# Transformer layers with recurrent mixing, attention and top-2 routed experts

A Trainium2 kernel in raw Bass, and a series of changes to it. Each change is traced through the code, then its result is given.

The kernel keeps the activations `X` in SBUF and runs its dense layers through streamed weights, each split into a high and a low F32R part and multiplied in three passes on PE. The last layer routes each of 512 tokens to two of 16 experts, scatters token indices into 23 blocks of 128 slots, and runs one hardware loop over those blocks. In each block SP loads the expert's weights into six ring buffers, S and V split them into `wh` and `wl`, PE forms gate, up and down products in `bank[0]` to `bank[3]`, and G gathers the next block's rows, which PE transposes and S and V split into `hgh` and `hgl`. Semaphores order all of this: `split_done` and `used_done` count the twelve weight pieces of a block, and a family of per-block semaphores, each raised by 16 beforehand, is waited on through `reach`, which adds the same 16. After the loop G gathers the two expert outputs of each token, which are weighted, normalised, added to `X` and stored.

## The inputs

The reference program's inputs, by name, type and shape:

~~~text
x: float32 [1, 512, 1024]
mem: float32 [1, 256, 1024]
norm_mix_pre: float32 [2, 1024]
norm_mix_post: float32 [2, 1024]
norm_ffn_pre: float32 [2, 1024]
norm_ffn_post: float32 [2, 1024]
mem_norm: float32 [1024]
w_mem_kv: float32 [2, 1024, 512]
w_in_a: float32 [1, 1024, 1792]
conv_w: float32 [1, 4, 768]
conv_b: float32 [1, 768]
w_gate_r: float32 [1, 6, 128, 128]
b_gate_r: float32 [1, 768]
w_gate_i: float32 [1, 6, 128, 128]
b_gate_i: float32 [1, 768]
lru_lambda: float32 [1, 768]
norm_kv: float32 [1024]
w_kv_shared: float32 [1024, 512]
w_in_b: float32 [1, 1024, 1024]
sinks: float32 [1, 12]
w_out: float32 [2, 1024, 1024]
w_ffn_in: float32 [2, 1024, 5632]
w_ffn_out: float32 [2, 2816, 1024]
c_2: float32 [1, 1024]
ctx_2: float32 [1, 256, 1024]
c_ctx_2: float32 [1024]
w_ada_2: float32 [1, 1024, 6144]
b_ada_2: float32 [1, 6144]
g_pre_mix_2: float32 [1, 1024]
g_post_mix_2: float32 [1, 1024]
g_pre_ffn_2: float32 [1, 1024]
g_post_ffn_2: float32 [1, 1024]
w_in_2: float32 [1, 1024, 1536]
conv_w_2: float32 [1, 3, 512]
conv_b_2: float32 [1, 512]
w_q_2: float32 [1, 128, 4, 4]
w_k_2: float32 [1, 128, 4, 4]
w_v_2: float32 [1, 128, 4, 4]
w_if_fwd_2: float32 [1, 1536, 8]
b_if_fwd_2: float32 [1, 8]
w_if_bwd_2: float32 [1, 1536, 8]
b_if_bwd_2: float32 [1, 8]
mlstm_norm_w_2: float32 [1, 512]
mlstm_skip_2: float32 [1, 512]
w_fourier_2: float32 [1, 4, 128, 128]
w_out_2: float32 [1, 1024, 1024]
w_router_group_2: float32 [1, 1024, 4]
b_router_group_2: float32 [1, 4]
w_router_expert_2: float32 [1, 1024, 16]
b_router_expert_2: float32 [1, 16]
w_gate_2: float32 [1, 16, 1024, 512]
w_up_2: float32 [1, 16, 1024, 512]
w_down_2: float32 [1, 16, 512, 1024]
~~~

## The kernel

This version passes the check below. Parts that the changes do not touch are left out, as marked.

~~~python
from contextlib import ExitStack
import numpy as np
import concourse.bass as bass
from concourse import mybir
F32 = mybir.dt.float32
F32R = mybir.dt.float32r
U32 = mybir.dt.uint32
ALU = mybir.AluOpType
ACT = mybir.ActivationFunctionType
AX = mybir.AxisListType.X
P = 128
D = 1024
KC = D // P
T = 512
TT = T // P
TM = 256
DFF = 2816
FC = DFF // P
DH = 64
Q_HEADS, KV_HEADS, MEM_HEADS = 12, 4, 4
SCALE = DH ** -0.5
EPS = 1e-6
NEG = -1e30
LRU_C = 8.0
HALF = 1024
MH = 4
MSCALE = float(P) ** -0.5
NCH = (TM + T) // P
CTX_CH = TM // P
ROWS = 36
NE, GROUPS, PER = 16, 4, 4
DE = 512
BLOCKS = 23
class Line:
    def __init__(self, sem):
        self.sem, self.n = sem, 0
    def now(self):
        return (self, self.n)
class Queue:
    def __init__(self, eng, line):
        self.eng, self.line, self.seen = eng, line, {}
    def need(self, *tokens):
        for line, n in tokens:
            if isinstance(n, int):
                if self.seen.get(line, 0) >= n:
                    continue
                self.seen[line] = n
            self.eng.wait_ge(line.sem, n)
    def do(self, op, *args, after=(), **kw):
        self.need(*after)
        op(*args, **kw).then_inc(self.line.sem, 1)
        self.line.n += 1
        return self.line.now()
def shape_constants():
    f = np.float32
    half = DH // 4 // 2
    inv = (f(1.0) / (f(500000.0) ** (np.arange(0, DH // 4, 2, dtype=f) / f(DH // 4)))).astype(f)
    ang = (np.arange(T, dtype=f)[:, None] * inv[None, :]).astype(f).astype(np.float64)
    rope_cos, rope_sin, swap = np.ones((P, T), f), np.zeros((P, T), f), np.zeros((P, P), f)
    for p in range(P):
        r = p % DH
        if r < half:
            rope_cos[p], rope_sin[p] = np.cos(ang[:, r]), -np.sin(ang[:, r])
            swap[p + half, p] = 1
        elif r < 2 * half:
            rope_cos[p], rope_sin[p] = np.cos(ang[:, r - half]), np.sin(ang[:, r - half])
            swap[p - half, p] = 1
    q, c = np.arange(P)[:, None] + P, np.arange(2 * P)[None]
    ok = (q - c >= 0) & (q - c < P)
# ... lines 70 to 75 left out
    def emb(n):
        a = (np.arange(n, dtype=f)[:, None] * freq).astype(f).astype(np.float64)
        e = np.concatenate([np.sin(a), np.cos(a)], -1).astype(f)
        return np.ascontiguousarray(e.T.reshape(4, P, n).transpose(1, 0, 2)).reshape(P, 4 * n)
# ... lines 80 to 88 left out
    parts = {
# ... lines 90 to 94 left out
        "iota": np.tile(np.arange(32)[None], (P, 1)), "token": s + P * np.arange(TT)[None],
# ... lines 96 to 103 left out
def program(nc, I, out):
    const_host, where, _ = shape_constants()
    V, S, G, PE, SP = nc.vector, nc.scalar, nc.gpsimd, nc.tensor, nc.sync
    top = ExitStack()
    with top:
        def sbuf(name, shape, dt=F32, ctx=top):
            return ctx.enter_context(nc.sbuf_tensor(name, shape, dt))
        def line(name):
            return Line(top.enter_context(nc.semaphore(name)))
# ... lines 113 to 118 left out
        bank = [top.enter_context(nc.psum_tensor(f"bank{i}", [P, 512], F32)) for i in range(8)]
# ... lines 120 to 122 left out
        X = sbuf("X", [P, KC, T])
        XH, XL = sbuf("XH", [P, KC, T], F32R), sbuf("XL", [P, KC, T], F32R)
# ... lines 125 to 130 left out
        def const(name):
            at, n = where[name]
            return con[:, at:at + n]
        ident = const("ident")
        def join():
            for q in engines:
                q.need(vec.line.now(), act.line.now(), pool.line.now(), pe.line.now(),
                       evac_act.now(), evac_vec.now(), used_done.now(), split_done.now())
        def load(queue, ln, dst, src, after=()):
            queue.need(*after)
            queue.eng.dma_start(dst, src).then_inc(ln.sem, 16)
            ln.n += 16
            return ln.now()
        g_count = [0]
        def three_pass(out_ap, w_h, w_l, x_h, x_l, first, last):
            PE.matmul(out_ap, w_h, x_h, start=first, stop=False, skip_group_check=True)
            PE.matmul(out_ap, w_h, x_l, start=False, stop=False, skip_group_check=True)
            return PE.matmul(out_ap, w_l, x_h, start=False, stop=last, skip_group_check=True)
        def split(g, s, value, slot=None, used=None):
            slot = s if slot is None else slot
            S.wait_ge(landed[slot].sem, value)
            S.wait_ge(used_done.sem, max(g - 1, 0) if used is None else used)
            S.activation(wh[:, s, :], ring[slot][:, :], ACT.Copy).then_inc(high_done.sem, 1)
            V.wait_ge(high_done.sem, g + 1)
            V.tensor_tensor(wl[:, s, :], ring[slot][:, :], wh[:, s, :].bitcast(F32),
                            ALU.subtract).then_inc(split_done.sem, 1)
        def stream(units, src, products, evacuate=None, marks=(0, 0), banks=(0, 1)):
            g0 = g_count[0]
            base = [ln.n for ln in landed]
            for b in banks:
                pe.need(*bank_free[b])
# ... lines 162 to 170 left out
            if units > 1:
                all_engines = [x.eng.engine for x in (vec, act, pe, sp)]
                with nc.Fori(1, units, 1, engines=all_engines) as i:
                    for s in range(2):
# ... lines 175 to 203 left out
        def columns_src(w, width=P, base=0):
            v = w.rearrange("(k p) n -> p k n", p=P)
            def src(i, s):
                return (v[:, :, bass.ds(i * (2 * P) + (base + s * P), P)],
                        lambda r: r.rearrange("p (k n) -> p k n", k=KC))
            return src
        def rows_src(w):
            v = w.rearrange("(k p) n -> p k n", p=P)
            def src(i, s):
                return v[:, bass.ds(i * 2 + s, 1), :], lambda r: r.rearrange("p (k n) -> p k n", k=1)
            return src
        def columns_products(n, xh, xl, to=0):
            def products(i, s, first):
                w_h = wh[:, s, :].rearrange("p (k n) -> p k n", k=KC)
                w_l = wl[:, s, :].rearrange("p (k n) -> p k n", k=KC)
                for k in range(KC):
                    last = three_pass(bank[to + s][:, 0:n], w_h[:, k, :], w_l[:, k, :], xh[:, k, 0:n],
                                      xl[:, k, 0:n], k == 0, k == KC - 1)
                return last
            return products
        def rows_products(xh, xl):
            def products(i, s, first):
                w_h = wh[:, s, :].rearrange("p (c n) -> p c n", c=KC)
                w_l = wl[:, s, :].rearrange("p (c n) -> p c n", c=KC)
                for c in range(KC):
                    x_h = xh[:, bass.ds(i * 2 + s, 1), :].rearrange("p a t -> p (a t)")
                    x_l = xl[:, bass.ds(i * 2 + s, 1), :].rearrange("p a t -> p (a t)")
                    last = three_pass(bank[c][:, :], w_h[:, c, :], w_l[:, c, :], x_h, x_l,
                                      first and s == 0, False)
                return last
            return products
        def flat(tile, index, n):
            return tile[:, bass.ds(index, 1), 0:n].rearrange("p a t -> p (a t)")
        def evac_to(tile, n, base=0):
            def evacuate(i, s, ln, value, off):
                dst = flat(tile, i * 2 + (s + base), n)
                if s == 0:
                    S.wait_ge(ln.sem, value)
                    S.activation(dst, bank[0][:, 0:n], ACT.Copy).then_inc(evac_act.sem, 1)
                    evac_act.n += 1
                else:
                    V.wait_ge(ln.sem, value)
                    V.tensor_copy(dst, bank[1][:, 0:n]).then_inc(evac_vec.sem, 1)
                    evac_vec.n += 1
            return evacuate
        def split_to(high, low, src, after, hi_bias=None):
            h = act.do(S.activation, high, src, ACT.Copy, after=after)
            return vec.do(V.tensor_tensor, low, src, high.bitcast(F32), ALU.subtract, after=[h])
# ... lines 252 to 268 left out
            def scaled(k):
                return vec.do(V.scalar_tensor_tensor, tmp[:, k % 2, 0:n], src[:, k, 0:n], gain[:, k:k + 1],
                              rstd_t[:, 0:n], ALU.mult, ALU.mult,
                              after=[ready, *([done[k % 2]] if done[k % 2] else [])])
# ... lines 273 to 288 left out
        def residual_add(M, gain, after=()):
            ready = norm_scale(lambda k: M[:, k, :], T, [vec.line.now(), act.line.now(), evac_act.now(),
                                                         evac_vec.now(), *after])
            done = [None, None]
            for k in range(KC):
                t = vec.do(V.scalar_tensor_tensor, tmp[:, k % 2, :], M[:, k, :], gain[:, k:k + 1], rstd_t[:, :],
                           ALU.mult, ALU.mult, after=[ready, *([done[k % 2]] if done[k % 2] else [])])
                done[k % 2] = pool.do(G.tensor_tensor, X[:, k, :], X[:, k, :], tmp[:, k % 2, :], ALU.add, after=[t])
        def banks_to(tile):
            for c in range(KC):
                q, op = ((act, S.copy), (vec, V.tensor_copy))[c % 2]
                bank_free[c] = [q.do(op, tile[:, c, :], bank[c][:, :], after=[used_done.now()])]
        def to_features(src, tiles, dst, after):
            for k in range(KC):
                pe.need(*bank_free[k], *after)
                for t in range(tiles):
                    tok = pe.do(PE.transpose, bank[k][:, t * P:(t + 1) * P], src[:, t, k * P:(k + 1) * P], ident)
                q, op = ((act, S.copy), (vec, V.tensor_copy))[k % 2]
                bank_free[k] = [q.do(op, dst[:, k, 0:tiles * P], bank[k][:, 0:tiles * P], after=[tok])]
# ... lines 308 to 361 left out
            def weigh(h):
                b = 4 + (h // 2) % 2
                o = DH * (h % 2)
                if h % 2 == 0:
                    pe.need(*bank_free[b])
                pe.need(pt_done[2 * h], pt_done[2 * h + 1])
                t = values(h, bank[b][o:o + DH, :], pt[:, h % 2, :, :])
                pt_free[h] = [t]
                if h % 2:
                    bank_free[b] = [put(h // 2, bank[b][:, :], t)]
# ... lines 372 to 378 left out
        def put_split(base):
            def put(c, src, t):
                h = act.do(S.activation, XH[:, base + c, :], src, ACT.Copy, after=[t])
                return vec.do(V.tensor_tensor, XL[:, base + c, :], src, XH[:, base + c, :].bitcast(F32),
                              ALU.subtract, after=[h])
            return put
        def memory_attention(ctx, tag, mq, mk, mv):
            def score(h, pair, dst):
                c, o = h // 2, DH * (h % 2)
                for a in range(2):
                    q = (2 * pair + a) * P
                    t = pe.do(PE.matmul, dst[:, a * 256:(a + 1) * 256], mq(c)[o:o + DH, q:q + P],
                              mk[o:o + DH, c, :], start=True, stop=True)
                return t
            def values(h, dst, pt):
                for j in range(2):
                    t = pe.do(PE.matmul, dst, mv[:, j, h * DH:(h + 1) * DH], pt[:, j, :], start=j == 0, stop=j == 1)
                return t
# ... lines 397 to 407 left out
        def r8(ap):
            return ap.rearrange("(r n) -> r n", n=P)
# ... lines 410 to 446 left out
        def memory_kv(l):
            w = I["w_mem_kv"][l]
            stream(1, columns_src(w), columns_products(TM, XH, XL), evac_to(mk[:, l], TM), (1, 1))
            def products(i, s, first):
                w_h = wh[:, s, :].rearrange("p (k n) -> p k n", k=KC)
                w_l = wl[:, s, :].rearrange("p (k n) -> p k n", k=KC)
                for mt in range(2):
                    for k in range(KC):
                        x_h, x_l = XH[:, k, mt * P:(mt + 1) * P], XL[:, k, mt * P:(mt + 1) * P]
                        last = three_pass(bank[s][:, mt * P:(mt + 1) * P], x_h, x_l, w_h[:, k, :], w_l[:, k, :],
                                          k == 0, k == KC - 1)
                return last
            def evacuate(i, s, ln, value, off):
                V.wait_ge(ln.sem, value)
                V.tensor_copy(mv[:, l, :, s * P:(s + 1) * P],
                              bank[s][:, 0:2 * P].rearrange("p (m n) -> p m n", m=2)).then_inc(evac_vec.sem, 1)
                evac_vec.n += 1
# ... lines 464 to 468 left out
        def finish(tag, gain):
            with ExitStack() as ctx:
                M = sbuf(f"{tag}_out", [P, KC, T], F32, ctx)
                banks_to(M)
                residual_add(M, gain)
                join()
        def ffn(l):
# ... lines 476 to 478 left out
            HH, HL = sbuf(f"hidden_high{l}", [P, FC, T], F32R, ctx), sbuf(f"hidden_low{l}", [P, FC, T], F32R, ctx)
            sg, hid = tmp[:, 0, :], tmp[:, 1, :]
            pair = I["w_ffn_in"][l].rearrange("(k p) (h n) -> p k h n", p=P, h=2)
            def src(i, s):
                return (pair[:, :, s, bass.ds(i * P, P)], lambda r: r.rearrange("p (k n) -> p k n", k=KC))
            def evacuate(i, s, ln, value, off):
                if s == 0:
                    S.wait_ge(ln.sem, value)
                    S.wait_ge(evac_vec.sem, off(2) + evac_vec.n)
                    S.activation(sg, bank[0][:, :], ACT.Silu).then_inc(evac_act.sem, 1)
                    evac_act.n += 1
                else:
                    V.wait_ge(ln.sem, value)
                    V.wait_ge(evac_act.sem, off(2) + evac_act.n)
                    V.tensor_tensor(hid, sg, bank[1][:, :], ALU.mult).then_inc(evac_vec.sem, 1)
# ... lines 494 to 507 left out
        def mix_out(tag, w, gain):
            join()
            stream(KC // 2, rows_src(w), rows_products(XH, XL), banks=range(8))
            finish(tag, gain)
# ... lines 512 to 569 left out
        KT = sbuf("keys", [P, KV_HEADS, T], F32, b_ctx)
        VS = sbuf("values", [P, TT, KV_HEADS * DH], F32, b_ctx)
# ... lines 572 to 581 left out
        join()
        def key_evac(i, s, ln, value, off):
            eng, op, ev = ((S, S.copy, evac_act), (V, V.tensor_copy, evac_vec))[s]
            eng.wait_ge(ln.sem, value)
            for a in range(2):
                for to in (0, DH):
                    op(KT[to:to + DH, 2 * s + a, :], bank[s][a * DH:(a + 1) * DH, :]).then_inc(ev.sem, 1)
                    ev.n += 1
        stream(1, columns_src(I["w_kv_shared"]), columns_products(T, XH, XL), key_evac, (4, 4))
        def value_products(i, s, first):
            w_h = wh[:, s, :].rearrange("p (k n) -> p k n", k=KC)
            w_l = wl[:, s, :].rearrange("p (k n) -> p k n", k=KC)
            for t4 in range(TT):
                for k in range(KC):
                    x_h, x_l = XH[:, k, t4 * P:(t4 + 1) * P], XL[:, k, t4 * P:(t4 + 1) * P]
                    last = three_pass(bank[s][:, t4 * P:(t4 + 1) * P], x_h, x_l, w_h[:, k, :], w_l[:, k, :],
                                      k == 0, k == KC - 1)
            return last
        def value_evac(i, s, ln, value, off):
            V.wait_ge(ln.sem, value)
            V.tensor_copy(VS[:, :, s * P:(s + 1) * P],
                          bank[s][:, :].rearrange("p (m n) -> p m n", m=TT)).then_inc(evac_vec.sem, 1)
            evac_vec.n += 1
        stream(1, columns_src(I["w_kv_shared"], base=KV_HEADS * DH), value_products, value_evac, (0, 2))
        join()
        def rope(chunks):
            for n, x in enumerate(chunks):
                b = 2 + n % 2
                t = pe.do(PE.matmul, bank[b][:, :], const("swap"), x, start=True, stop=True, after=[*bank_free[b]])
                u = vec.do(V.tensor_tensor, rot[:, n % 2, :], bank[b][:, :], const("rope_sin"), ALU.mult, after=[t])
                bank_free[b] = [u]
                w = vec.do(V.tensor_tensor, x, x, const("rope_cos"), ALU.mult, after=[t])
                vec.do(V.tensor_tensor, x, x, rot[:, n % 2, :], ALU.add, after=[u, w])
# ... lines 615 to 633 left out
        def window_values(h, dst, pt):
            g = h // (Q_HEADS // KV_HEADS)
            for blk in range(TT):
                for j in range(2):
                    v = VS[:, max(blk - 1 + j, 0), g * DH:(g + 1) * DH]
                    t = pe.do(PE.matmul, dst[:, blk * P:(blk + 1) * P], v, pt[:, j, blk * P:(blk + 1) * P],
                              start=j == 0, stop=j == 1, skip_group_check=True)
            return t
# ... lines 642 to 670 left out
        def section(j, n):
            return mod[:, j, 8 * n:8 * n + 8]
# ... lines 673 to 678 left out
        PRE_MIX, PRE_MIX_CTX, POST_MIX, PRE_FFN, POST_FFN = (gains[:, n, :] for n in range(5))
        join()
        m_ctx = ExitStack()
        TALL = TM + T
# ... lines 683 to 685 left out
        with ExitStack() as p_ctx:
            ctx_x = sbuf("ctx_features", [P, KC, TM], F32, p_ctx)
            CH, CL = sbuf("ctx_high", [P, KC, TM], F32R, p_ctx), sbuf("ctx_low", [P, KC, TM], F32R, p_ctx)
# ... lines 689 to 697 left out
            def both_products(i, s, first):
                columns_products(T, XH, XL)(i, s, first)
                return columns_products(TM, CH, CL, to=2)(i, s, first)
            def both_evac(i, s, ln, value, off):
                eng, op, ev = ((S, S.copy, evac_act), (V, V.tensor_copy, evac_vec))[s]
                eng.wait_ge(ln.sem, value)
                for b, lo, n in ((s, TM, T), (2 + s, 0, TM)):
                    dst = xm[:, bass.ds(i * 2 + s, 1), lo:lo + n].rearrange("p a t -> p (a t)")
                    op(dst, bank[b][:, 0:n]).then_inc(ev.sem, 1)
                    ev.n += 1
# ... lines 708 to 820 left out
        def in_order(tile, d, ch):
            a = tile[32 * d:32 * d + MH, ch * P:(ch + 1) * P]
            return a[:, ::-1] if d else a
# ... lines 824 to 870 left out
        for h in range(MH):
            for n, (src, tile) in enumerate(((ac, ktok), (xm, vtok))):
                for half in range(2):
                    b = 4 + 2 * n + half
                    cnt = 4 if half == 0 else 2
                    for c in range(cnt):
                        ch = 4 * half + c
                        t = pe.do(PE.matmul, bank[b][:, c * P:(c + 1) * P], src[:, h, ch * P:(ch + 1) * P],
                                  bd[:, 1 + n, h, :], start=True, stop=True)
                    q, op = ((act, S.copy), (vec, V.tensor_copy))[half]
                    q.do(op, tile[:, 4 * half:4 * half + cnt, 0:P],
                         bank[b][:, 0:cnt * P].rearrange("p (c n) -> p c n", c=cnt), after=[t])
            join()
# ... lines 884 to 948 left out
        slots_u = sbuf("pair_slots", [P, 2, TT], U32)
        etab_u = sbuf("block_expert", [P, BLOCKS], U32)
        h2d = nc.dram_tensor("h2_tokens", (T, D), F32, kind="Internal").ap()
        idxd = nc.dram_tensor("slot_token", ((BLOCKS + 1) * P, 1), U32, kind="Internal").ap()
        yd = nc.dram_tensor("slot_output", (BLOCKS * P, D), F32, kind="Internal").ap()
        H2 = sbuf("h2", [P, KC, T], F32, r_ctx)
        h2t = sbuf("h2_tok", [P, TT, D], F32, r_ctx)
        wrt, brow = sbuf("w_router", [P, KC, 20], F32, r_ctx), sbuf("b_router", [1, 20], F32, r_ctx)
        zero_u = sbuf("zero_slots", [P, BLOCKS + 1], U32, r_ctx)
        lr, lz = line("router_landed"), line("slots_zeroed")
        load(act, lr, wrt[:, :, 0:4], I["w_router_group_2"][0].rearrange("(k p) n -> p k n", p=P))
# ... lines 960 to 971 left out
            for k in range(KC):
                t = pe.do(PE.matmul, bank[0][:, t4 * 20:t4 * 20 + 20], H2[:, k, t4 * P:(t4 + 1) * P], wrt[:, k, :],
                          start=k == 0, stop=False, after=[lr.now()])
            logits = pe.do(PE.matmul, bank[0][:, t4 * 20:t4 * 20 + 20], ones[0:1, :], brow[:, :], start=False, stop=True)
        for t4 in range(TT):
            for half in range(2):
                b = 1 + (2 * t4 + half) % 6
                pe.need(*bank_free[b])
                for c in range(4):
                    k = 4 * half + c
                    t = pe.do(PE.transpose, bank[b][:, c * P:(c + 1) * P], H2[:, k, t4 * P:(t4 + 1) * P], ident)
                q, op = ((act, S.copy), (vec, V.tensor_copy))[half]
                bank_free[b] = [q.do(op, h2t[:, t4, half * 512:(half + 1) * 512], bank[b][:, :], after=[t])]
        lh2 = line("h2_stored")
        load(act, lh2, h2d.rearrange("(t p) d -> p t d", p=P), h2t[:, :, :], after=[vec.line.now(), act.line.now()])
        small = {}
        def sm(name, *shape):
            small[name] = sbuf(f"r_{name}", [P, *shape], F32, r_ctx)
            return small[name]
        def seq(op, *args, **kw):
            return vec.do(op, *args, after=[vec.line.now(), act.line.now(), pe.line.now()], **kw)
        def bc(ap, *shape):
            return ap.broadcast_to([P, *shape])
        lg, el = sm("logits", TT, 20), sm("chosen", TT, PER)
        g1, pen = sm("max", TT, 1), sm("penalty", TT, 4)
        ohg, oh1, oh2 = sm("group", TT, 4), sm("first", TT, 4), sm("second", TT, 4)
        e4, prod = sm("exp", TT, 4), sm("product", TT, 4, 4)
        m1, m2, psel = sm("m1", TT, 1), sm("m2", TT, 1), sm("psel", TT, 1)
        A = [sm("pair1", TT, NE), sm("pair2", TT, NE)]
        asum, slot = sm("pairs", TT, NE), sm("slot", TT, NE)
        cnt, nb, inc, st_ = sm("count", NE), sm("blocks", NE), sm("blocks_to", NE), sm("start", NE)
        etf, cmpb = sm("expert_of", BLOCKS), sm("compare", BLOCKS, NE)
        seq(V.tensor_copy, lg[:, :, :], bank[0][:, 0:80].rearrange("p (t n) -> p t n", t=TT))
        iota4 = const("iota")[:, 0:4].unsqueeze(1).broadcast_to([P, TT, 4])
        def first_max(onehot, x, m):
            seq(V.tensor_reduce, m[:, :, 0], x, AX, ALU.max)
            seq(V.tensor_tensor, pen[:, :, :], x, bc(m[:, :, :], TT, 4), ALU.is_lt)
            seq(V.scalar_tensor_tensor, pen[:, :, :], pen[:, :, :], 100.0, iota4, ALU.mult, ALU.add)
            seq(V.tensor_reduce, g1[:, :, 0], pen[:, :, :], AX, ALU.min)
            seq(V.tensor_tensor, onehot[:, :, :], iota4, bc(g1[:, :, :], TT, 4), ALU.is_equal)
        first_max(ohg, lg[:, :, 0:4], m1)
        seq(V.tensor_tensor, e4[:, :, :], lg[:, :, 0:4], bc(m1[:, :, :], TT, 4), ALU.subtract)
        act.do(S.activation, e4[:, :, :], e4[:, :, :], ACT.Exp, after=[vec.line.now()])
        seq(V.tensor_reduce, psel[:, :, 0], e4[:, :, :], AX, ALU.add)
        seq(V.reciprocal, psel[:, :, :], psel[:, :, :])
        seq(V.tensor_tensor, prod[:, :, :, :], lg[:, :, 4:20].rearrange("p t (g e) -> p t g e", g=4),
            ohg[:, :, :].unsqueeze(3).broadcast_to([P, TT, 4, 4]), ALU.mult)
        seq(V.tensor_reduce, el[:, :, :], prod[:, :, :, :].rearrange("p t g e -> p t e g"), AX, ALU.add)
        first_max(oh1, el[:, :, :], m1)
        seq(V.scalar_tensor_tensor, el[:, :, :], oh1[:, :, :], NEG, el[:, :, :], ALU.mult, ALU.add)
        first_max(oh2, el[:, :, :], m2)
        seq(V.tensor_tensor, m2[:, :, :], m2[:, :, :], m1[:, :, :], ALU.subtract)
        act.do(S.activation, m2[:, :, :], m2[:, :, :], ACT.Exp, after=[vec.line.now()])
        seq(V.tensor_scalar, m1[:, :, :], m2[:, :, :], 1.0, None, ALU.add)
        seq(V.reciprocal, m1[:, :, :], m1[:, :, :])
        seq(V.tensor_tensor, wts[:, 0, :], m1[:, :, 0], psel[:, :, 0], ALU.mult)
        seq(V.tensor_tensor, wts[:, 1, :], wts[:, 0, :], m2[:, :, 0], ALU.mult)
        for a, oh in zip(A, (oh1, oh2)):
            seq(V.tensor_tensor, a[:, :, :].rearrange("p t (g e) -> p t g e", g=4),
                ohg[:, :, :].unsqueeze(3).broadcast_to([P, TT, 4, 4]),
                oh[:, :, :].unsqueeze(2).broadcast_to([P, TT, 4, 4]), ALU.mult)
        seq(V.tensor_tensor, asum[:, :, :], A[0][:, :, :], A[1][:, :, :], ALU.add)
        pe.need(vec.line.now())
        for t4 in range(TT):
            dst = bank[1][:, t4 * NE:(t4 + 1) * NE]
            for u in range(t4 + 1):
                pe.do(PE.matmul, dst, const("before") if u == t4 else ones[:, :], asum[:, u, :], start=u == 0,
                      stop=u == t4)
        for u in range(TT):
            pe.do(PE.matmul, bank[1][:, TT * NE:(TT + 1) * NE], ones[:, :], asum[:, u, :], start=u == 0, stop=u == TT - 1)
        seq(V.tensor_copy, cnt[:, :], bank[1][:, TT * NE:(TT + 1) * NE])
        seq(V.tensor_scalar, nb[:, :], cnt[:, :], 0.0, None, ALU.is_gt)
        for m in range(1, TT):
            seq(V.scalar_tensor_tensor, nb[:, :], cnt[:, :], float(P * m), nb[:, :], ALU.is_gt, ALU.add)
        seq(V.tensor_tensor_scan, inc[:, :], ones[:, 0:NE], nb[:, :], 0.0, ALU.mult, ALU.add)
        seq(V.tensor_tensor, st_[:, :], inc[:, :], nb[:, :], ALU.subtract)
        seq(V.tensor_scalar, st_[:, :], st_[:, :], float(P), None, ALU.mult)
        seq(V.tensor_tensor, slot[:, :, :], bank[1][:, 0:TT * NE].rearrange("p (t n) -> p t n", t=TT),
            st_[:, :].unsqueeze(1).broadcast_to([P, TT, NE]), ALU.add)
        for j in range(2):
            seq(V.tensor_tensor, A[j][:, :, :], A[j][:, :, :], slot[:, :, :], ALU.mult)
            seq(V.tensor_reduce, g1[:, :, 0], A[j][:, :, :], AX, ALU.add)
            seq(V.tensor_copy, slots_u[:, j, :], g1[:, :, 0])
        seq(V.tensor_tensor, cmpb[:, :, :], inc[:, :].unsqueeze(1).broadcast_to([P, BLOCKS, NE]),
            const("iota")[:, 0:BLOCKS].unsqueeze(2).broadcast_to([P, BLOCKS, NE]), ALU.is_le)
        seq(V.tensor_reduce, etf[:, :], cmpb[:, :, :], AX, ALU.add)
        seq(V.tensor_scalar, etf[:, :], etf[:, :], float(NE - 1), None, ALU.min)
        table = seq(V.tensor_copy, etab_u[:, :], etf[:, :])
        tok_u = sbuf("token_ids", [P, TT], U32, r_ctx)
        seq(V.tensor_copy, tok_u[:, :], const("token"))
        lsc = line("slots_scattered")
        pool.need(vec.line.now(), lz.now())
        for j in range(2):
            for t4 in range(TT):
                G.indirect_dma_start(idxd, bass.IndirectOffsetOnAxis(ap=slots_u[:, j, t4:t4 + 1], axis=0),
                                     tok_u[:, t4:t4 + 1], None).then_inc(lsc.sem, 16)
                lsc.n += 16
        pool.need(lsc.now(), lh2.now())
        vec.need(lh2.now())
        act.need(lh2.now(), lsc.now())
        join()
        r_ctx.close()
        e_ctx = ExitStack()
        slots6 = [*ring, *(sbuf(f"ring{i}", [P, HALF], F32, e_ctx) for i in (4, 5))]
        idx = sbuf("slot_tokens", [P, 1], U32, e_ctx)
        hg = sbuf("gathered", [P, D], F32, e_ctx)
        hgh, hgl = sbuf("gathered_high", [P, KC, P], F32R, e_ctx), sbuf("gathered_low", [P, KC, P], F32R, e_ctx)
        sg, av = sbuf("expert_silu", [P, DE], F32, e_ctx), sbuf("expert_hidden", [P, DE], F32, e_ctx)
        ath, atl = sbuf("hidden_high", [P, 4, P], F32R, e_ctx), sbuf("hidden_low", [P, 4, P], F32R, e_ctx)
        yt = sbuf("expert_out", [P, D], F32, e_ctx)
        l_idx, l_hg, l_turn, l_hgh, l_hgl = (line(n) for n in (
            "index_landed", "rows_gathered", "rows_turned", "gathered_high_done", "gathered_low_done"))
        l_silu, l_av, l_at, l_ath, l_atl, l_y0, l_y1, l_st = (line(n) for n in (
            "silu_done", "hidden_done", "hidden_turned", "hidden_high_done", "hidden_low_done", "out0_done",
            "out1_done", "out_stored"))
        for q, lines in ((act, (l_silu, l_ath, l_y0, l_hgh, l_st)), (vec, (l_av, l_atl, l_y1, l_hgl)), (pe, (l_at,))):
            for ln in lines:
                q.eng.sem_inc(ln.sem, 16)
        def reach(eng, ln, value):
            eng.wait_ge(ln.sem, value + 16)
        wg = I["w_gate_2"][0].rearrange("e (k p) n -> e p k n", p=P)
        wu = I["w_up_2"][0].rearrange("e (k p) n -> e p k n", p=P)
        wd = I["w_down_2"][0].rearrange("e (k p) n -> e p k n", p=P)
        l_seen = line("index_seen")
        def gather(b, first):
            if not first:
                G.wait_ge(l_turn.sem, b)
            G.dma_start(idx[:, :], idxd[bass.ds(b * P, P), :] if not first else idxd[0:P, :]).then_inc(l_idx.sem, 16)
            G.wait_ge(l_idx.sem, b * 16 + 16)
            G.sem_inc(l_seen.sem, 1)
            G.indirect_dma_start(hg[:, :], None, h2d, bass.IndirectOffsetOnAxis(ap=idx[:, 0:1], axis=0)).then_inc(
                l_hg.sem, 16)
        def turn_rows(b):
            PE.wait_ge(l_hg.sem, b * 16 + 16)
            reach(PE, l_hgl, b * 2)
            for k in range(KC):
                t = PE.transpose(bank[4 + k // 4][:, (k % 4) * P:(k % 4 + 1) * P], hg[:, k * P:(k + 1) * P], ident)
            t.then_inc(l_turn.sem, 1)
            for half in range(2):
                src = bank[4 + half][:, :].rearrange("p (k n) -> p k n", k=4)
                S.wait_ge(l_turn.sem, b + 1)
                S.activation(hgh[:, 4 * half:4 * half + 4, :], src, ACT.Copy).then_inc(l_hgh.sem, 1)
                reach(V, l_hgh, b * 2 + (half + 1))
                V.tensor_tensor(hgl[:, 4 * half:4 * half + 4, :], src, hgh[:, 4 * half:4 * half + 4, :].bitcast(F32),
                                ALU.subtract).then_inc(l_hgl.sem, 1)
        for q in engines:
            q.need(*[x for b in range(8) for x in bank_free[b]])
        gather(0, True)
        turn_rows(0)
        SP.wait_ge(vec.line.sem, table[1])
        g0 = g_count[0]
        base = [ln.n for ln in landed]
        moe_engines = [x.eng.engine for x in (vec, act, pe, sp, pool)]
        with nc.Fori(0, BLOCKS, 1, engines=moe_engines) as b:
            e = SP.value_load(etab_u[0:1, bass.ds(b, 1)], min_val=0, max_val=NE - 1)
            for q in range(12):
                slot_q = q % 6
                SP.wait_ge(split_done.sem, b * 12 + (g0 + q - 5))
                if q < 8:
                    src = (wg if q < 4 else wu)[bass.ds(e, 1), :, 2 * (q % 4):2 * (q % 4) + 2, :].rearrange(
                        "e p k n -> (e p) k n")
                    dst = slots6[slot_q][:, :].rearrange("p (k n) -> p k n", k=2)
                else:
                    src = wd[bass.ds(e, 1), :, q - 8, :].rearrange("e p n -> (e p) n")
                    dst = slots6[slot_q][:, :]
                SP.dma_start(dst, src).then_inc(landed[slot_q].sem, 16)
            def split_q(q):
                g = b * 12 + (g0 + q)
                s = q % 2
                S.wait_ge(landed[q % 6].sem, b * 32 + (base[q % 6] + 16 * (q // 6 + 1)))
                S.wait_ge(used_done.sem, g - 1)
                S.activation(wh[:, s, :], slots6[q % 6][:, :], ACT.Copy).then_inc(high_done.sem, 1)
                V.wait_ge(high_done.sem, g + 1)
                V.tensor_tensor(wl[:, s, :], slots6[q % 6][:, :], wh[:, s, :].bitcast(F32),
                                ALU.subtract).then_inc(split_done.sem, 1)
            def wide(q):
                g, s = b * 12 + (g0 + q), q % 2
                PE.wait_ge(split_done.sem, g + 1)
                out_b = bank[q // 4]
                for c in range(2):
                    k = 2 * (q % 4) + c
                    w_h, w_l = wh[:, s, c * DE:(c + 1) * DE], wl[:, s, c * DE:(c + 1) * DE]
                    last = three_pass(out_b[:, :], hgh[:, k, :], hgl[:, k, :], w_h, w_l, k == 0, k == KC - 1)
                last.then_inc(used_done.sem, 1)
            reach(PE, l_hgl, b * 2 + 2)
            reach(PE, l_silu, b)
            for q in range(4):
                split_q(q)
                wide(q)
            split_q(4)
            S.wait_ge(used_done.sem, b * 12 + (g0 + 4))
            reach(S, l_av, b)
            S.activation(sg[:, :], bank[0][:, :], ACT.Silu).then_inc(l_silu.sem, 1)
            reach(PE, l_av, b)
            for q in range(4, 8):
                if q > 4:
                    split_q(q)
                wide(q)
            split_q(8)
            V.wait_ge(used_done.sem, b * 12 + (g0 + 8))
            reach(V, l_silu, b + 1)
            reach(V, l_at, b)
            V.tensor_tensor(av[:, :], sg[:, :], bank[1][:, :], ALU.mult).then_inc(l_av.sem, 1)
            gather(b + 1, False)
            turn_rows(b + 1)
            split_q(9)
            reach(PE, l_av, b + 1)
            reach(PE, l_atl, b)
            for k in range(4):
                t = PE.transpose(bank[6][:, k * P:(k + 1) * P], av[:, k * P:(k + 1) * P], ident)
            t.then_inc(l_at.sem, 1)
            src6 = bank[6][:, :].rearrange("p (k n) -> p k n", k=4)
            reach(S, l_at, b + 1)
            S.wait_ge(used_done.sem, b * 12 + g0)
            S.activation(ath[:, :, :], src6, ACT.Copy).then_inc(l_ath.sem, 1)
            reach(V, l_ath, b + 1)
            V.tensor_tensor(atl[:, :, :], src6, ath[:, :, :].bitcast(F32), ALU.subtract).then_inc(l_atl.sem, 1)
            reach(PE, l_atl, b + 1)
            reach(PE, l_y0, b)
            reach(PE, l_y1, b)
            for q in range(8, 12):
                if q > 9:
                    split_q(q)
                s, k = q % 2, q - 8
                PE.wait_ge(split_done.sem, b * 12 + (g0 + q + 1))
                for n in range(2):
                    last = three_pass(bank[2 + n][:, :], ath[:, k, :], atl[:, k, :], wh[:, s, n * 512:(n + 1) * 512],
                                      wl[:, s, n * 512:(n + 1) * 512], k == 0, k == 3)
                last.then_inc(used_done.sem, 1)
            S.wait_ge(used_done.sem, b * 12 + (g0 + 12))
            reach(S, l_st, b * 16)
            S.copy(yt[:, 0:512], bank[2][:, :]).then_inc(l_y0.sem, 1)
            V.wait_ge(used_done.sem, b * 12 + (g0 + 12))
            reach(V, l_st, b * 16)
            V.tensor_copy(yt[:, 512:1024], bank[3][:, :]).then_inc(l_y1.sem, 1)
            reach(S, l_y0, b + 1)
            reach(S, l_y1, b + 1)
            S.dma_start(yd[bass.ds(b * P, P), :], yt[:, :]).then_inc(l_st.sem, 16)
        g_count[0] = g0 + 12 * BLOCKS
        used_done.n = split_done.n = high_done.n = g_count[0]
        l_st.n, l_hgl.n = 16 * BLOCKS + 16, 2 * (BLOCKS + 1) + 16
        for q in engines:
            q.need(l_st.now(), l_hgl.now())
        join()
        e_ctx.close()
        ga, gb = sbuf("out_first", [P, 2, D]), sbuf("out_second", [P, 2, D])
        fo, grow = sbuf("final", [P, 2, D]), sbuf("gain_row", [P, D])
        ss = sbuf("sum_squares", [P, TT])
        lga, lout = line("pairs_gathered"), [line(f"output_stored{z}") for z in range(2)]
        for k in range(KC):
            t = pe.do(PE.matmul, bank[6 + k // 4][:, (k % 4) * P:(k % 4 + 1) * P], POST_FFN[:, k:k + 1].broadcast_to([P, P]),
                      ident, start=True, stop=True)
        for half in range(2):
            gain_ready = vec.do(V.tensor_copy, grow[:, half * 512:(half + 1) * 512], bank[6 + half][:, :], after=[t])
        ends = [[], []]
        for t4 in range(TT):
            z = t4 % 2
            pool.need(*ends[z])
            for j, dst in enumerate((ga, gb)):
                G.indirect_dma_start(dst[:, z, :], None, yd,
                                     bass.IndirectOffsetOnAxis(ap=slots_u[:, j, t4:t4 + 1], axis=0)).then_inc(lga.sem, 16)
                lga.n += 16
            pool.need(lga.now())
            b = 2 * z
            pe.need(*bank_free[b], *bank_free[b + 1])
            for k in range(KC):
                tx = pe.do(PE.transpose, bank[b + k // 4][:, (k % 4) * P:(k % 4 + 1) * P], X[:, k, t4 * P:(t4 + 1) * P],
                           ident)
            t = vec.do(V.tensor_scalar, ga[:, z, :], ga[:, z, :], wts[:, 0, t4:t4 + 1], None, ALU.mult, after=[lga.now()])
            t = vec.do(V.scalar_tensor_tensor, ga[:, z, :], gb[:, z, :], wts[:, 1, t4:t4 + 1], ga[:, z, :], ALU.mult,
                       ALU.add, after=[t])
            t = act.do(S.activation, gb[:, z, :], ga[:, z, :], ACT.Square, accum_out=ss[:, t4:t4 + 1], after=[t])
            t = vec.do(V.tensor_scalar, ss[:, t4:t4 + 1], ss[:, t4:t4 + 1], 1.0 / D, EPS, ALU.mult, ALU.add, after=[t])
            t = vec.do(V.reciprocal, ss[:, t4:t4 + 1], ss[:, t4:t4 + 1], after=[t])
            t = act.do(S.activation, ss[:, t4:t4 + 1], ss[:, t4:t4 + 1], ACT.Sqrt, after=[t])
            t = vec.do(V.scalar_tensor_tensor, fo[:, z, :], ga[:, z, :], ss[:, t4:t4 + 1], grow[:, :], ALU.mult,
                       ALU.mult, after=[t, gain_ready, *ends[z]])
            for half in range(2):
                cols = slice(half * 512, (half + 1) * 512)
                tt_ = vec.do(V.tensor_tensor, fo[:, z, cols], fo[:, z, cols], bank[b + half][:, :], ALU.add, after=[t, tx])
                bank_free[b + half] = [tt_]
            ends[z] = [tt_, load(act, lout[z], out[0, t4 * P:(t4 + 1) * P, :], fo[:, z, :], after=[tt_])]
        for q in (act, sp):
            q.need(lout[0].now(), lout[1].now())
INPUTS = [
    "x", "mem", "norm_mix_pre", "norm_mix_post", "norm_ffn_pre", "norm_ffn_post", "mem_norm", "w_mem_kv",
    "w_in_a", "conv_w", "conv_b", "w_gate_r", "b_gate_r", "w_gate_i", "b_gate_i", "lru_lambda", "norm_kv",
    "w_kv_shared", "w_in_b", "sinks", "w_out", "w_ffn_in", "w_ffn_out", "c_2", "ctx_2", "c_ctx_2", "w_ada_2",
    "b_ada_2", "g_pre_mix_2", "g_post_mix_2", "g_pre_ffn_2", "g_post_ffn_2", "w_in_2", "conv_w_2", "conv_b_2",
    "w_q_2", "w_k_2", "w_v_2", "w_if_fwd_2", "b_if_fwd_2", "w_if_bwd_2", "b_if_bwd_2", "mlstm_norm_w_2",
    "mlstm_skip_2", "w_fourier_2", "w_out_2", "w_router_group_2", "b_router_group_2", "w_router_expert_2",
    "b_router_expert_2", "w_gate_2", "w_up_2", "w_down_2",
]
def kernel(**inputs):
    import concourse.bacc as bacc
    from concourse.bass_utils import run_bass_kernel_spmd
    nc = bacc.Bacc("TRN2", target_bir_lowering=False, num_devices=1)
    constants, _, dft_t = shape_constants()
    given = {name: np.ascontiguousarray(inputs[name]) for name in INPUTS}
    given["constants"], given["dft_t"] = constants, dft_t
    arrays, aps = {}, {}
    for name, a in given.items():
        arrays[f"in_{name}"] = a
        aps[name] = nc.dram_tensor(f"in_{name}", a.shape, mybir.dt.from_np(a.dtype), kind="ExternalInput").ap()
    out = nc.dram_tensor("out_hidden", (1, T, D), F32, kind="ExternalOutput").ap()
    program(nc, aps, out)
    r = run_bass_kernel_spmd(nc, [arrays], core_ids=[0])
    return r.results[0]["out_hidden"]
~~~

## The check

Each version is built for the chip and then run in the instruction-level simulator with its race detector on. The run must end, and the outputs must be finite and agree with the reference within bounds. A version can fail by a data race (a PSUM bank conflict among them), a semaphore race, a deadlock, NaN or inf, wrong values, a read of memory that it has not written, or a refusal by the build. The simulator fills memory that was never written with NaN and refuses most reads of bytes that still belong to an earlier tile.

## Change 1, to the kernel above

~~~diff
--- before.py
+++ after.py
@@ -1153,16 +1153,16 @@
                     w_h, w_l = wh[:, s, c * DE:(c + 1) * DE], wl[:, s, c * DE:(c + 1) * DE]
                     last = three_pass(out_b[:, :], hgh[:, k, :], hgl[:, k, :], w_h, w_l, k == 0, k == KC - 1)
                 last.then_inc(used_done.sem, 1)
-            reach(PE, l_hgl, b * 2 + 2)
-            reach(PE, l_silu, b)
+            PE.wait_ge(l_hgl.sem, b * 2 + 2)
+            PE.wait_ge(l_silu.sem, b)
             for q in range(4):
                 split_q(q)
                 wide(q)
             split_q(4)
             S.wait_ge(used_done.sem, b * 12 + (g0 + 4))
-            reach(S, l_av, b)
+            S.wait_ge(l_av.sem, b)
             S.activation(sg[:, :], bank[0][:, :], ACT.Silu).then_inc(l_silu.sem, 1)
-            reach(PE, l_av, b)
+            PE.wait_ge(l_av.sem, b)
             for q in range(4, 8):
                 if q > 4:
                     split_q(q)
~~~

The change replaces four `reach` calls in the expert loop, PE's on `l_hgl`, `l_silu` and `l_av` and S's on `l_av`, with `wait_ge` calls on the same numbers without the added 16. Two things are to be checked: whether PE's first `wide` products read `hgh` and `hgl` only after the block's values are written, and whether `bank[0]`, `bank[1]` and `sg` are rewritten only after the previous block's reads.

`turn_rows(b)` has S copy two halves into `hgh` and V subtract two halves into `hgl`, each subtraction behind `reach(V, l_hgh, b * 2 + (half + 1))`. As `l_hgl` holds 16 from the start, `PE.wait_ge(l_hgl.sem, b * 2 + 2)` holds nothing back for b up to 7. But `wide(0)` opens with `PE.wait_ge(split_done.sem, g + 1)`, g = `b * 12 + g0`, and that count needs V's split of this block's first piece, queued on V behind both subtractions. The Trainium skill's page "PSUM — Partial Sum Buffer" calls the VectorE queue strict FIFO, so both buffers are written.

In block b-1 PE still passes `reach(PE, l_av, b + 1)`, there 16 + b, before transposing `av`. V's product behind that count read `sg` and `bank[1]` and had itself waited on `reach(V, l_silu, b + 1)`, so `Silu` had read `bank[0]`. PE therefore enters block b with all three reads over. S rewrites `sg` after `S.wait_ge(used_done.sem, b * 12 + (g0 + 4))`, which needs four `wide` calls of block b, and inherits the same order.

Verdict: it passes the check.

Result: the version passed the check.

## Change 2, on top of change 1

~~~diff
--- before.py
+++ after.py
@@ -1084,11 +1084,6 @@
         l_silu, l_av, l_at, l_ath, l_atl, l_y0, l_y1, l_st = (line(n) for n in (
             "silu_done", "hidden_done", "hidden_turned", "hidden_high_done", "hidden_low_done", "out0_done",
             "out1_done", "out_stored"))
-        for q, lines in ((act, (l_silu, l_ath, l_y0, l_hgh, l_st)), (vec, (l_av, l_atl, l_y1, l_hgl)), (pe, (l_at,))):
-            for ln in lines:
-                q.eng.sem_inc(ln.sem, 16)
-        def reach(eng, ln, value):
-            eng.wait_ge(ln.sem, value + 16)
         wg = I["w_gate_2"][0].rearrange("e (k p) n -> e p k n", p=P)
         wu = I["w_up_2"][0].rearrange("e (k p) n -> e p k n", p=P)
         wd = I["w_down_2"][0].rearrange("e (k p) n -> e p k n", p=P)
@@ -1103,7 +1098,7 @@
                 l_hg.sem, 16)
         def turn_rows(b):
             PE.wait_ge(l_hg.sem, b * 16 + 16)
-            reach(PE, l_hgl, b * 2)
+            PE.wait_ge(l_hgl.sem, b * 2)
             for k in range(KC):
                 t = PE.transpose(bank[4 + k // 4][:, (k % 4) * P:(k % 4 + 1) * P], hg[:, k * P:(k + 1) * P], ident)
             t.then_inc(l_turn.sem, 1)
@@ -1111,7 +1106,7 @@
                 src = bank[4 + half][:, :].rearrange("p (k n) -> p k n", k=4)
                 S.wait_ge(l_turn.sem, b + 1)
                 S.activation(hgh[:, 4 * half:4 * half + 4, :], src, ACT.Copy).then_inc(l_hgh.sem, 1)
-                reach(V, l_hgh, b * 2 + (half + 1))
+                V.wait_ge(l_hgh.sem, b * 2 + (half + 1))
                 V.tensor_tensor(hgl[:, 4 * half:4 * half + 4, :], src, hgh[:, 4 * half:4 * half + 4, :].bitcast(F32),
                                 ALU.subtract).then_inc(l_hgl.sem, 1)
         for q in engines:
@@ -1169,26 +1164,26 @@
                 wide(q)
             split_q(8)
             V.wait_ge(used_done.sem, b * 12 + (g0 + 8))
-            reach(V, l_silu, b + 1)
-            reach(V, l_at, b)
+            V.wait_ge(l_silu.sem, b + 1)
+            V.wait_ge(l_at.sem, b)
             V.tensor_tensor(av[:, :], sg[:, :], bank[1][:, :], ALU.mult).then_inc(l_av.sem, 1)
             gather(b + 1, False)
             turn_rows(b + 1)
             split_q(9)
-            reach(PE, l_av, b + 1)
-            reach(PE, l_atl, b)
+            PE.wait_ge(l_av.sem, b + 1)
+            PE.wait_ge(l_atl.sem, b)
             for k in range(4):
                 t = PE.transpose(bank[6][:, k * P:(k + 1) * P], av[:, k * P:(k + 1) * P], ident)
             t.then_inc(l_at.sem, 1)
             src6 = bank[6][:, :].rearrange("p (k n) -> p k n", k=4)
-            reach(S, l_at, b + 1)
+            S.wait_ge(l_at.sem, b + 1)
             S.wait_ge(used_done.sem, b * 12 + g0)
             S.activation(ath[:, :, :], src6, ACT.Copy).then_inc(l_ath.sem, 1)
-            reach(V, l_ath, b + 1)
+            V.wait_ge(l_ath.sem, b + 1)
             V.tensor_tensor(atl[:, :, :], src6, ath[:, :, :].bitcast(F32), ALU.subtract).then_inc(l_atl.sem, 1)
-            reach(PE, l_atl, b + 1)
-            reach(PE, l_y0, b)
-            reach(PE, l_y1, b)
+            PE.wait_ge(l_atl.sem, b + 1)
+            PE.wait_ge(l_y0.sem, b)
+            PE.wait_ge(l_y1.sem, b)
             for q in range(8, 12):
                 if q > 9:
                     split_q(q)
@@ -1199,17 +1194,17 @@
                                       wl[:, s, n * 512:(n + 1) * 512], k == 0, k == 3)
                 last.then_inc(used_done.sem, 1)
             S.wait_ge(used_done.sem, b * 12 + (g0 + 12))
-            reach(S, l_st, b * 16)
+            S.wait_ge(l_st.sem, b * 16)
             S.copy(yt[:, 0:512], bank[2][:, :]).then_inc(l_y0.sem, 1)
             V.wait_ge(used_done.sem, b * 12 + (g0 + 12))
-            reach(V, l_st, b * 16)
+            V.wait_ge(l_st.sem, b * 16)
             V.tensor_copy(yt[:, 512:1024], bank[3][:, :]).then_inc(l_y1.sem, 1)
-            reach(S, l_y0, b + 1)
-            reach(S, l_y1, b + 1)
+            S.wait_ge(l_y0.sem, b + 1)
+            S.wait_ge(l_y1.sem, b + 1)
             S.dma_start(yd[bass.ds(b * P, P), :], yt[:, :]).then_inc(l_st.sem, 16)
         g_count[0] = g0 + 12 * BLOCKS
         used_done.n = split_done.n = high_done.n = g_count[0]
-        l_st.n, l_hgl.n = 16 * BLOCKS + 16, 2 * (BLOCKS + 1) + 16
+        l_st.n, l_hgl.n = 16 * BLOCKS, 2 * (BLOCKS + 1)
         for q in engines:
             q.need(l_st.now(), l_hgl.now())
         join()
~~~

The change removes the initial `sem_inc` of 16 and the `reach` helper, turns the remaining `reach` calls into `wait_ge` on the bare numbers, and takes 16 off the final `l_st.n` and `l_hgl.n`. Two things are to be checked: whether every wait on these semaphores names a count that matches increments starting from zero, and whether the final `l_st` and `l_hgl` counts equal what the loop produces.

`l_silu`, `l_av`, `l_at`, `l_ath`, `l_atl`, `l_y0` and `l_y1` get one increment per block, `l_hgh` and `l_hgl` two per `turn_rows`, `l_st` 16 per block. From zero, a wait on one of the first seven for this block's work names `b + 1`, as in `V.wait_ge(l_silu.sem, b + 1)`, and one for the previous block's names `b`, as in `V.wait_ge(l_at.sem, b)`. `V.wait_ge(l_hgh.sem, b * 2 + (half + 1))` counts two copies per earlier call plus those of this call up to this half. The four waits that the version it starts from had already made bare now count real increments too: `turn_rows(0)` to `turn_rows(b)` make the `b * 2 + 2` that PE awaits. Block 0's waits for 0 pass at once and guard buffers that no earlier block used. Each awaited increment stands earlier in the text or belongs to an earlier block, so these waits close no circle.

`turn_rows` runs once before the loop and 23 times inside: 24 calls, 48 increments, equal to `2 * (BLOCKS + 1)`. The 23 stores give 368, equal to `16 * BLOCKS`. The final `q.need` therefore passes exactly when the last store and subtraction are over.

Verdict: it passes the check.

Result: the version passed the check.

## Change 3, to the kernel above

~~~diff
--- before.py
+++ after.py
@@ -1169,8 +1169,8 @@
                 wide(q)
             split_q(8)
             V.wait_ge(used_done.sem, b * 12 + (g0 + 8))
-            reach(V, l_silu, b + 1)
-            reach(V, l_at, b)
+            V.wait_ge(l_silu.sem, b + 1)
+            V.wait_ge(l_at.sem, b)
             V.tensor_tensor(av[:, :], sg[:, :], bank[1][:, :], ALU.mult).then_inc(l_av.sem, 1)
             gather(b + 1, False)
             turn_rows(b + 1)
~~~

The change makes V's two waits before the `av` product, on `l_silu` and `l_at`, `wait_ge` calls on the same numbers without the 16 that `reach` adds. Two things are to be checked: whether V reads `sg` only after S's `Silu` of the same block has written it, and whether V rewrites `av` only after PE's transposes of the previous block's `av` have finished.

S's queue in block b holds `Silu` into `sg`, then the `wh` copies of `split_q(5)` to `split_q(8)`. `l_silu` carries 16 beforehand, so `V.wait_ge(l_silu.sem, b + 1)` is met at once for b up to 15. But V's own split of piece 8 stands ahead of the `av` product and waits for `high_done` at `b * 12 + g0 + 9`, which needs S's copy of piece 8, queued four copies after `Silu`. The Trainium skill's page "PSUM — Partial Sum Buffer" states that the ScalarE queue is strict FIFO, so `sg` is written when V passes that split.

PE reads `av` in the four transposes that raise `l_at`. In block b-1, S passes `reach(S, l_at, b + 1)`, there 16 + b, before it writes `ath` and raises `l_ath`; V passes `reach(V, l_ath, b + 1)`, also 16 + b, before it writes `atl`. That V wait stands ahead of block b's product on V's queue. The transposes of the previous `av` are therefore over before V rewrites it, and the bare `l_at` wait had nothing left to order.

Verdict: it passes the check.

Result: the version passed the check.

## Change 4, to the kernel above

~~~diff
--- before.py
+++ after.py
@@ -1103,7 +1103,7 @@
                 l_hg.sem, 16)
         def turn_rows(b):
             PE.wait_ge(l_hg.sem, b * 16 + 16)
-            reach(PE, l_hgl, b * 2)
+            PE.wait_ge(l_hgl.sem, b * 2)
             for k in range(KC):
                 t = PE.transpose(bank[4 + k // 4][:, (k % 4) * P:(k % 4 + 1) * P], hg[:, k * P:(k + 1) * P], ident)
             t.then_inc(l_turn.sem, 1)
~~~

The change makes PE's wait on `l_hgl` in `turn_rows` a `wait_ge` on `b * 2`, where `reach` added 16 to that number. Two things are to be checked: whether PE's transposes rewrite `bank[4]` and `bank[5]` only after V's previous subtractions into `hgl` have read them, and whether S's previous copies into `hgh` have read those banks by then.

Inside the loop `turn_rows(b + 1)` is called in block b, so its PE wait names `(b + 1) * 2`, and with 16 in `l_hgl` from the start the bare form is met too early to guard the banks. At the top of the same block PE passes `reach(PE, l_hgl, b * 2 + 2)`, which is 16 plus the two subtractions of each of `turn_rows(0)` to `turn_rows(b)`. That is the very count the banks need: V has read `bank[4]` and `bank[5]` for every earlier call before PE issues even the first `wide` product, and the transposes come after eight of those on PE's queue. In `turn_rows(0)` the number is 0, with no earlier subtraction to wait for, and the loop over `engines` ahead of it waits on every `bank_free` entry.

Each V subtraction stands behind `reach(V, l_hgh, b * 2 + (half + 1))`, which counts exactly S's copies into `hgh` up to that half. A count of 16 + 2b + 2 on `l_hgl` therefore includes both of S's reads of the two banks for every earlier call.

Verdict: it passes the check.

Result: the version passed the check.
